# A change to a kernel

A Trainium2 kernel in raw Bass. Each change is traced through the code before it is run; then its result is given, and at the end why.

## The inputs

From the reference program:

~~~python
D_MODEL = 1024
BATCH = 1
SEQ = 128
DEPTH = 2
DEC_BATCH = 1
DEC_SEQ = 512
PAST_LEN = 128
GRID_W = 64
HEAD_DIM = 64
N_RET_HEADS = 8
N_NA_HEADS = 8
RET_WIDTH = N_RET_HEADS * HEAD_DIM
NA_WIDTH = N_NA_HEADS * HEAD_DIM
MIX_WIDTH = RET_WIDTH + NA_WIDTH
IN_WIDTH = 4 * RET_WIDTH + 3 * NA_WIDTH
D_FF = 2816
CONV_W = 3
CHUNK = 128
NA_KH_MAX = 8
NA_KW = 16
NA_QB = 16
NA_KB = 2 * NA_KW
ATTN_QBLOCK = 128
ROPE_BASE = 10000.0
EPS = 1e-6
NEG_INF = -1e9
kernel_name = "hymba_retention_natten_prefix_dit"
_drawn_inputs = setup_inputs
def setup_inputs(seed: int = 0) -> dict:
    key = jax.random.key(seed)
    ks = jax.random.split(key, 24)
    f32 = jnp.float32
    def nrm(k, shape, scale):
        return scale * jax.random.normal(k, shape, f32)
    decay_base = jnp.log(jnp.power(2.0, 5.0 + jnp.arange(N_RET_HEADS, dtype=f32)) - 1.0)
    return {
        'x_prompt': nrm(ks[0], (BATCH, SEQ, D_MODEL), 1.0),
        'x_sample': nrm(ks[1], (DEC_BATCH, DEC_SEQ, D_MODEL), 1.0),
        'c': nrm(ks[2], (DEC_BATCH, D_MODEL), 1.0),
        'cache_na_k': nrm(ks[3], (DEC_BATCH, DEPTH, PAST_LEN, N_NA_HEADS, HEAD_DIM), 1.0),
        'cache_na_v': nrm(ks[4], (DEC_BATCH, DEPTH, PAST_LEN, N_NA_HEADS, HEAD_DIM), 1.0),
        'state_ret_fwd': nrm(ks[5], (DEC_BATCH, DEPTH, N_RET_HEADS, HEAD_DIM, HEAD_DIM), 0.5),
        'state_ret_bwd': nrm(ks[6], (DEC_BATCH, DEPTH, N_RET_HEADS, HEAD_DIM, HEAD_DIM), 0.5),
        'c_ctx': nrm(ks[7], (D_MODEL,), 1.0),
        'ada_w': nrm(ks[8], (DEPTH, D_MODEL, 6 * D_MODEL), 0.5 * D_MODEL ** -0.5),
        'ada_b': nrm(ks[9], (DEPTH, 6 * D_MODEL), 0.02),
        'g_pre_mix': 1.0 + nrm(ks[10], (DEPTH, D_MODEL), 0.05),
        'g_post_mix': 1.0 + nrm(ks[11], (DEPTH, D_MODEL), 0.05),
        'g_pre_ffn': 1.0 + nrm(ks[12], (DEPTH, D_MODEL), 0.05),
        'g_post_ffn': 1.0 + nrm(ks[13], (DEPTH, D_MODEL), 0.05),
        'w_in': nrm(ks[14], (DEPTH, D_MODEL, IN_WIDTH), D_MODEL ** -0.5),
        'ret_decay_fwd': decay_base + nrm(ks[15], (DEPTH, N_RET_HEADS), 0.1),
        'ret_decay_bwd': decay_base + nrm(ks[16], (DEPTH, N_RET_HEADS), 0.1),
        'na_rpb': nrm(ks[17], (DEPTH, N_NA_HEADS, 2 * NA_KH_MAX - 1, 2 * NA_KW - 1), 0.5),
        'w_out': nrm(ks[18], (DEPTH, MIX_WIDTH, D_MODEL), MIX_WIDTH ** -0.5),
        'w_up': nrm(ks[19], (DEPTH, D_MODEL, 2 * D_FF), D_MODEL ** -0.5),
        'conv_w': nrm(ks[20], (DEPTH, CONV_W, 2 * D_FF), CONV_W ** -0.5),
        'conv_b': nrm(ks[21], (DEPTH, 2 * D_FF), 0.02),
        'w_down': nrm(ks[22], (DEPTH, D_FF, D_MODEL), D_FF ** -0.5),
    }
def setup_inputs(seed=0):
    import zlib
    import numpy as np
    out = dict(_drawn_inputs(seed))
    spreads = {}
    factors = {'state_ret_fwd': 8.0, 'state_ret_bwd': 8.0, 'conv_b': 5.187}
    for name, (base, spread) in spreads.items():
        noise = np.random.default_rng([zlib.crc32(name.encode()), seed]).standard_normal(out[name].shape)
        drawn = base * np.exp(spread * noise) if base else spread * noise
        out[name] = jnp.asarray(drawn.astype(out[name].dtype))
    for name, factor in factors.items():
        out[name] = (out[name] * factor).astype(out[name].dtype)
    return out
~~~

## The kernel

This version passes the check below. Parts that the changes do not touch are left out, as marked.

~~~python
from contextlib import ExitStack
import numpy as np
import concourse.bass as bass
from concourse import mybir
F32 = mybir.dt.float32
F32R = mybir.dt.float32r
F16 = mybir.dt.float16
ACT = mybir.ActivationFunctionType
ALU = mybir.AluOpType
AX = mybir.AxisListType
P = 128
D = 1024
DEPTH = 2
CTX = 128
LAT = 512
TOK = CTX + LAT
NT = TOK // P
# ... lines 18 to 20 left out
DH = 64
H = 8
HP = H // 2
F = 2816
KD = D // P
KF = F // P
W = 512
NB_IN = 7
W_IN_COL = [0, 1, 2, 3, 6, 4, 5]
EPS = 1e-6
NEG = -1e9
BIG = 3.0e38
SCALE = DH ** -0.5
CB = 16
NQB = GRID_W // CB
DIST = 7 * P
SLOTS = 4
ADA = 6 * KD
ADA_FIRST = 2 * KD
G_IN = NB_IN * 4
# ... lines 41 to 45 left out
BIAS_ROUND = 12
GS = ADA + GW
ROUNDS = GS // SLOTS
# ... lines 49 to 51 left out
LEAD_ROUNDS = ADA_FIRST // SLOTS
S_OUT0 = NB_IN * 8
S_UP0 = S_OUT0 + G_OUT + 4
S_DOWN0 = S_UP0 + G_UP
S_HALF = (G_DOWN + ADA_FIRST) // 2
assert GS % SLOTS == 0 and GW % SLOTS == 0 and S_HALF % SLOTS == 0 and S_DOWN0 + 2 * S_HALF == GS
assert S_UP0 % SLOTS == 0 and W_UP0 % SLOTS == 0 and ADA_FIRST + 4 * NB_IN + 4 == ADA
# ... lines 59 to 65 stand in the diff
def stream_ada(col):
    if col < ADA_FIRST:
# ... lines 68 to 74 stand in the diff
NBIAS = 5
def key_blocks(jb):
# ... lines 77 to 83 left out
def build(nc, t):
    with ExitStack() as ctx:
        def sem(name):
            return ctx.enter_context(nc.semaphore(name))
        def sb(name, shape, dt=F32, stack=ctx):
            return stack.enter_context(nc.sbuf_tensor(name, shape, dt))
        x = sb("x", [P, NT, D])
# ... lines 91 to 93 left out
        ident = sb("ident", [P, P])
        rope = sb("rope", [P, 2, NT - 1, DH])
        dist = sb("dist", [P, DIST], F16)
        qpos = sb("qpos", [P, 2, LAT], F16)
        kpos = sb("kpos", [P, 2])
        masks = sb("masks", [P, NBIAS, CB])
        cond = sb("cond", [P, 2, D])
        ada_sq = sb("ada_sq", [P, D])
        par = sb("par", [P, NPAR])
        mod = sb("mod", [P, ADA, 2])
        gain = sb("gain", [P, KD, 2])
# ... lines 105 to 108 left out
        lgp = sb("lgp", [P, 2, HP])
        kdec = sb("kdec", [P, 2, H])
        st0 = sb("st0", [P, 2, HP, DH])
        ctx_kT = sb("ctx_kT", [P, HP, P])
# ... lines 113 to 127 left out
        aT_hi = sb("aT_hi", [P, KD, TOK], F32R)
        with ExitStack() as s:
            y_ffn = sb("y_ffn", [P, NT, W], F32, s)
            zt_ffn = sb("zt_ffn", [P, D], F32, s)
        aT_lo = sb("aT_lo", [P, KD, TOK], F32R)
        with ExitStack() as s:
            qT = sb("qT", [P, HP, TOK], F32, s)
# ... lines 135 to 138 left out
            kT = sb("kT", [P, HP, TOK], F32, s)
            vt = sb("vt", [P, NT, H, DH], F32, s)
            sg = sb("sg", [P, NT, W], F32, s)
# ... lines 142 to 151 left out
            with ExitStack() as s2:
# ... lines 153 to 155 left out
                with ExitStack() as s3:
                    oT = sb("oT", [P, HP, TOK], F32, s3)
# ... lines 158 to 161 left out
        with ExitStack() as s:
# ... lines 163 to 165 left out
            zt = sb("zt", [P, D], F32, s)
            gb_mix = sb("gb_mix", [P, 2, D], F32, s)
            sq_mix = sb("sq_mix", [P, D], F32, s)
        with ExitStack() as s:
            m = sb("m", [P, KF, TOK], F32, s)
            cv = sb("cv", [P, 4, TOK], F32, s)
            gb_ffn = sb("gb_ffn", [P, 2, D], F32, s)
            sq_ffn = sb("sq_ffn", [P, W], F32, s)
        bank = [ctx.enter_context(nc.psum_tensor(f"bank{i}", [P, 512], F32)) for i in range(8)]
        CTX_BANK = (4, 7)
        PER, PRIME, LEAD = {}, {}, {}
        def counted(name, per, prime=0, lead=0):
# ... lines 178 to 183 stand in the diff
        raw_full = [counted(f"raw_full{i}", 16 * ROUNDS, 0, 16 * LEAD_ROUNDS) for i in range(SLOTS)]
        raw_free = [counted(f"raw_free{i}", ROUNDS, 1, LEAD_ROUNDS) for i in range(SLOTS)]
        ada_part = counted("ada_part", ADA, 0, ADA_FIRST)
# ... lines 187 to 192 left out
        mod_done = counted("mod_done", 5)
# ... lines 194 to 200 left out
        norm_tp = counted("norm_tp", 2 * KD)
        norm_mod = counted("norm_mod", 2 * KD)
        norm_hi = counted("norm_hi", 2 * KD)
        norm_lo = counted("norm_lo", 2 * KD)
        in_done = counted("in_done", NB_IN * (NT - 1))
# ... lines 206 to 209 left out
        qk_T = counted("qk_T", 4 * NT)
# ... lines 211 to 216 left out
        qf_exp = counted("qf_exp", HP)
        qf_done = counted("qf_done", HP)
# ... lines 219 to 221 left out
        ret_oT = counted("ret_oT", HP + 1)
# ... lines 223 to 233 left out
        mix_lo = counted("mix_lo", 2 * NT)
# ... lines 235 to 245 left out
        gb_done = counted("gb_done", 8)
# ... lines 247 to 261 left out
        primed = sem("primed")
# ... lines 263 to 267 left out
        def at(s_, layer, n):
            return layer * PER[s_] + (n + PRIME[s_] + LEAD[s_])
        def full(s, layer):
            return raw_full[s % SLOTS], at(raw_full[s % SLOTS], layer, 16 * (s // SLOTS + 1))
        def freed(s, layer):
            return raw_free[s % SLOTS], at(raw_free[s % SLOTS], layer, s // SLOTS + 1)
# ... lines 274 to 282 left out
        def qk_bank(b, tt):
# ... lines 284 to 299 stand in the diff
                    rnd = r if layer is None else sp_.snap(layer * ROUNDS + r + LEAD_ROUNDS)
                    for s in range(SLOTS):
# ... lines 302 to 308 stand in the diff
                                 (dec[:, 0, :], t["dec_f"][lay].to_broadcast([P, H])),
                                 (dec[:, 1, :], t["dec_b"][lay].to_broadcast([P, H])),
# ... lines 311 to 313 left out
                    sp_.dma_start(dst, src).then_inc(par_in, 16)
                stream(layer, 0, BIAS_ROUND)
                sp_.dma_start(bias_raw[:], t["bias"][lay].rearrange("o p n -> p (o n)")).then_inc(bias_in, 16)
                sp_.wait_ge(st_done, at(st_done, layer, 1))
                sp_.dma_start(t["st"][lay].rearrange("o p n -> (o p) n"), stt[:]).then_inc(kv_out, 16)
                sp_.wait_ge(in_copied, at(in_copied, layer, 3 * NT))
                sp_.dma_start(t["nv"][lay].rearrange("o p n -> (o p) n"), vn[:, 0, :]).then_inc(kv_out, 16)
                sp_.dma_start(vt[:, 0, :, 0:DH], vn[:, 0, :].rearrange("p (h d) -> p h d", h=H)).then_inc(v_moved, 16)
                for r in range(ROWS):
                    tt, p0 = 1 + r // 2, GRID_W * (r % 2)
                    for jb in range(NQB):
# ... lines 325 to 334 stand in the diff
                sp_.dma_start(dst, x[:, tt, :]).then_inc(y_out, 16)
            sp_.wait_ge(y_out, 16 * NT)
            sp_.wait_ge(kv_out, 16 * 3 * DEPTH)
        @block.gpsimd
        def _(pool):
            for n, (s_, k) in enumerate((s_, k) for s_, k in PRIME.items() if k):
                pool.memset(prime[:, n:n + 1], 0.0).then_inc(s_, k)
            pool.memset(eps[:], EPS).then_inc(primed, 1)
            with pool.Fori(0, DEPTH) as layer:
                pool.wait_ge(bias_in, at(bias_in, layer, 16))
                for e_, part in enumerate([1, 0, 1, 2, 1]):
                    pool.tensor_tensor(
                        bias[:, :, e_, :].rearrange("p h (r c) -> p h r c", c=CB),
                        bias_raw[:].rearrange("p (h r) k -> p h r k", h=H)[:, :, :, part * CB:(part + 1) * CB],
                        masks[:, e_, :].unsqueeze(1).unsqueeze(1).to_broadcast([P, H, ROWS, CB]),
# ... lines 350 to 375 left out
        def blk(ap):
            return ap.rearrange("p (a q) -> p a q", a=4)
        def grid(ap, jb):
            return ap.rearrange("p (r c) -> p r c", c=GRID_W)[:, :, CB * jb:CB * (jb + 1)]
        def tap(i, c, j):
# ... lines 381 to 389 stand in the diff
                act.wait_ge(w_used, at(w_used, layer, g - 3))
                act.activation(w_hi[:, g % 4, 0:n], raw[:, s % 4, 0:n], ACT.Copy).then_inc(hi_done, 1)
            def pre_norm(w, layer):
                for tt in range(NT):
# ... lines 394 to 397 left out
                    act.activation(std[:, tt:tt + 1], ssq[:, 0, tt:tt + 1], ACT.Sqrt, bias=eps[:],
                                   scale=1.0 / D).then_inc(pre_std, 1)
# ... lines 400 to 402 left out
                for k in range(KD):
                    i = KD * w + k
                    act.wait_ge(norm_mod, at(norm_mod, layer, i + 1))
                    act.activation(aT_hi[:, k, :], tf[:, k % 2, :], ACT.Copy).then_inc(norm_hi, 1)
                for g in range(first + 2, first + 4):
                    split_hi(g, layer)
            def toe_table(h, layer):
                if h >= 2:
                    act.wait_ge(ret_p, at(ret_p, layer, 5 * (h - 1)))
                act.activation(toe[:, h % 2, :], dist[:], ACT.Copy, scale=lg[:, 0, h:h + 1]).then_inc(toe_lin, 1)
                act.wait_ge(toe_min, at(toe_min, layer, h + 1))
                act.activation(toe[:, h % 2, :], toe[:, h % 2, :], ACT.Exp).then_inc(toe_exp, 1)
            def query_decay(a, layer):
                if a >= 2:
                    act.wait_ge(ret_av, at(ret_av, layer, 10 * (a - 1)))
                act.activation(qf[:, a % 2, 0, :], qpos[:, 0, :], ACT.Exp, scale=lgp[:, 0, a:a + 1])
                act.activation(qf[:, a % 2, 1, :], qpos[:, 1, :], ACT.Exp,
# ... lines 420 to 423 left out
            def qk_evac(b, layer):
                dst = qT if b in (0, 5) else kT
# ... lines 426 to 429 left out
                for tt in range(NT):
                    act.wait_ge(qk_tp, at(qk_tp, layer, NT * qk_blocks.index(b) + tt + 1))
                    src = blk(bank[qk_bank(b, tt)][:])
                    if b < 2 or tt == 0:
                        act.activation(dst[:, :, tt * P:(tt + 1) * P], src, ACT.Copy, scale=scale).then_inc(qk_T, 1)
                        continue
                    for i in range(2):
                        i_ = act.activation(
                            dst[:, :, P:TOK].rearrange("p a (j r c) -> p a j r c", j=NQB, r=ROWS)[:, :, :, 2 * tt - 2 + i, :],
                            src.rearrange("p a (i j c) -> p a i j c", i=2, j=NQB)[:, :, i, :, :], ACT.Copy, scale=scale)
                    i_.then_inc(qk_T, 1)
            def gate_rows(w, layer):
                gb = gb_ffn if w else gb_mix
                for i in range(4):
                    act.wait_ge(gb_mm, at(gb_mm, layer, 4 * w + i + 1))
                    act.activation(gb[:, i // 2, (i % 2) * W:(i % 2 + 1) * W], bank[GB_BANKS[i]][:],
                                   ACT.Copy).then_inc(gb_done, 1)
            def half_squares(w, n, layer):
                for tt in range(NT):
# ... lines 449 to 454 left out
                    if n == 1:
                        act.wait_ge(y_base, at(y_base, layer, w + 1))
                        act.activation(std[:, tt:tt + 1], ssq[:, 1, tt:tt + 1], ACT.Sqrt, bias=base[:, tt:tt + 1],
                                       scale=1.0 / D).then_inc(post_std, 1)
            with act.Fori(0, DEPTH) as the_layer:
# ... lines 460 to 463 left out
                for b in range(NB_IN):
# ... lines 465 to 469 left out
                    if b == 3:
                        act.wait_ge(lg_step, at(lg_step, layer, LG_ALL))
                        for d in range(2):
                            i_ = act.activation(kdec[:, d, :], lg[:, d, :], ACT.Exp, scale=kpos[:, d:d + 1])
# ... lines 474 to 476 left out
                    for tt in range(NT):
# ... lines 478 to 480 left out
                        src = bank[in_bank(b, tt)][:]
                        if b == 3:
                            act.activation(sg[:, tt, :], src, ACT.Silu).then_inc(in_copied, 1)
                            continue
                        if b == 2:
                            act.activation(vt[:, tt, :, 0:DH], src.rearrange("p (h d) -> p h d", h=H),
                                           ACT.Copy).then_inc(in_copied, 1)
                        else:
                            act.activation((vn if b == 4 else tm)[:, tt, :], src, ACT.Copy).then_inc(in_copied, 1)
                    split_hi(4 * (b + 1) + 3, layer)
                    if b == 3:
                        layer = stage(act, the_layer)
                        for h in range(H):
                            if h + 1 < H:
                                toe_table(h + 1, layer)
                            if h % 2 == 0 and h // 2 + 1 < HP:
# ... lines 497 to 499 left out
                        pair_out(HP - 1, layer)
                        act.activation(oT[:, :, LAT:TOK], blk(bank[4][:]), ACT.Copy).then_inc(ret_oT, 1)
# ... lines 502 to 511 left out
                                           scale=1.0 / DH).then_inc(gn_std, 1)
                qk_evac(6, layer)
# ... lines 514 to 520 stand in the diff
                    if i < NU:
                        jb, h = UNITS[i]
# ... lines 523 to 537 left out
                    if i % 8 == 5 and i >= 8:
                        jb = i // 8 - 1
                        act.wait_ge(na_av, at(na_av, layer, H * (jb + 1)))
                        src = blk(bank[5 + jb % 2][:])
                        if jb == NQB:
                            act.activation(aT_hi[:, HP:KD, 0:P], src, ACT.Copy).then_inc(mix_hi, 1)
                        else:
                            for a in range(HP):
                                e_ = act.activation(grid(aT_hi[:, HP + a, P:TOK], jb),
                                                    src[:, a, :].rearrange("p (r c) -> p r c", c=CB), ACT.Copy)
# ... lines 548 to 553 stand in the diff
                split_hi(W_OUT0 + 7, layer)
                half_squares(0, 1, layer)
                layer = stage(act, the_layer)
                pre_norm(1, layer)
                with act.Fori(0, KF // 2) as j:
                    def gate_silu(c):
                        act.wait_ge(conv_done, at(conv_done, layer, 4 * j + c + 1))
                        act.activation(cv[:, c, :], cv[:, c, :], ACT.Silu).then_inc(silu_done, 1)
                    for c in range(4):
# ... lines 563 to 569 left out
                        act.activation(w_hi[:, c, :], raw[:, c, :], ACT.Copy).then_inc(hi_done, 1)
# ... lines 571 to 577 stand in the diff
                        split_hi(W_DOWN0 + gi + 2, layer)
                    n, i = divmod(gi, len(DOWN_KT))
# ... lines 580 to 584 left out
                    if gi == len(DOWN_KT):
                        half_squares(1, 0, layer)
# ... lines 587 to 594 stand in the diff
                dve.tensor_tensor(w_lo[:, g % 4, 0:n], raw[:, s % 4, 0:n], w_hi[:, g % 4, 0:n].bitcast(F32),
                                  ALU.subtract).then_inc(raw_free[s % 4], 1)
            def ada_products(col, src, slot, start):
                dve.tensor_tensor_reduce(ada_sq[:], src, cond[:, 0, :], 1.0, start, ALU.mult, ALU.add,
                                         mod[:, col, 0:1]).then_inc(ada_part, 1)
                dve.tensor_tensor_reduce(src, src, cond[:, 1, :], 1.0, start, ALU.mult, ALU.add,
                                         mod[:, col, 1:2]).then_inc(raw_free[slot], 1)
            def ada(col, layer):
                s = stream_ada(col)
                dve.wait_ge(*full(s, layer))
                n = col - ADA_FIRST if col >= ADA_FIRST else col + ADA - ADA_FIRST
                dve.wait_ge(ada_part, at(ada_part, layer, n))
                ada_products(col, raw[:, s % 4, :], s % 4, 0.0 if col < ADA_FIRST else par[:, C_AB + col:C_AB + col + 1])
            def times_gain(f0, c0, plus):
                return dve.scalar_tensor_tensor(mod[:, f0:f0 + KD, :], mod[:, f0:f0 + KD, :], plus,
                                                par[:, c0:c0 + KD].unsqueeze(2).to_broadcast([P, KD, 2]),
                                                ALU.add, ALU.mult)
            def pre_norm(w, layer):
                for tt in range(NT):
# ... lines 614 to 617 left out
                    dve.tensor_scalar(diag[:, tt, :], ident[:], rstd[:, tt:tt + 1], None, ALU.mult).then_inc(diag_done, 1)
                if w == 0:
                    dve.tensor_tensor(mod[:, 0:ADA_FIRST, :], mod[:, 0:ADA_FIRST, :],
                                      par[:, C_AB:C_AB + ADA_FIRST].unsqueeze(2).to_broadcast([P, ADA_FIRST, 2]),
                                      ALU.add).then_inc(mod_done, 1)
                    dve.wait_ge(mod_done, at(mod_done, layer, 1))
                    times_gain(KD, C_GM, 1.0).then_inc(mod_done, 1)
                    dve.wait_ge(mod_done, at(mod_done, layer, MOD_PRE))
                else:
                    dve.wait_ge(mod_done, at(mod_done, layer, MOD_ALL))
                sh = 3 * KD * w
# ... lines 629 to 631 left out
                for k in range(KD + 1):
                    i = KD * w + k
                    if k < KD:
                        dve.wait_ge(norm_tp, at(norm_tp, layer, i + 1))
                        if k >= 2:
                            dve.wait_ge(norm_lo, at(norm_lo, layer, i - 1))
                        dve.tensor_scalar(tf[:, k % 2, 0:CTX], bank[CTX_BANK[k % 2]][:, 0:P],
                                          mod[:, sh + KD + k, 0:1], mod[:, sh + k, 0:1], ALU.mult, ALU.add)
                        dve.tensor_scalar(tf[:, k % 2, CTX:TOK], bank[5 + k % 2][:],
                                          mod[:, sh + KD + k, 1:2], mod[:, sh + k, 1:2], ALU.mult,
                                          ALU.add).then_inc(norm_mod, 1)
                    if k >= 1:
                        dve.wait_ge(norm_hi, at(norm_hi, layer, i))
                        dve.tensor_tensor(aT_lo[:, k - 1, :], tf[:, (k - 1) % 2, :], aT_hi[:, k - 1, :].bitcast(F32),
                                          ALU.subtract).then_inc(norm_lo, 1)
# ... lines 647 to 694 left out
            def rotate(b, layer):
                for tt in range(NT):
# ... lines 697 to 706 left out
                    src = ps_[:].rearrange("p (h g e f) -> p h g e f", h=H, g=2, e=2)
# ... lines 708 to 729 left out
            def decay_queries(a, layer):
                dve.wait_ge(qf_exp, at(qf_exp, layer, a + 1))
                dve.tensor_tensor(qf[:, a % 2, :, :], qf[:, a % 2, :, :],
                                  qT[:, a, P:TOK].unsqueeze(1).to_broadcast([P, 2, LAT]), ALU.mult).then_inc(qf_done, 1)
# ... lines 734 to 759 left out
            def group_norm(layer):
                for i in range(NT):
# ... lines 762 to 768 left out
                    dve.tensor_tensor(xc[:, tt, :].rearrange("p (h d) -> p h d", h=H), o,
                                      gn[:, 1, tt, :].unsqueeze(2).to_broadcast([P, H, DH]),
# ... lines 771 to 776 left out
                for i in range(NT):
# ... lines 778 to 783 left out
                    dve.tensor_tensor(x3, x3, gn[:, 3, tt, :].unsqueeze(2).to_broadcast([P, H, DH]),
                                      ALU.mult).then_inc(gn_step, 1)
                    dve.wait_ge(gn_step, at(gn_step, layer, n + 2))
                    dve.tensor_tensor(sg[:, tt, :], xc[:, tt, :], sg[:, tt, :], ALU.mult).then_inc(ret_done, 1)
            def post_norm(w, layer):
                gb, y, z = (gb_ffn, y_ffn, zt_ffn) if w else (gb_mix, y_mix, zt)
                dve.wait_ge(gb_done, at(gb_done, layer, 4 * w + 4))
                for tt in range(NT):
# ... lines 792 to 797 left out
                    src = bank[tt if w else out_bank[1][tt]][:]
                    dve.scalar_tensor_tensor(z[:, 0:W], y[:, tt, :], rstd[:, tt:tt + 1], gb[:, c, 0:W],
                                             ALU.mult, ALU.mult).then_inc(post_y, 1)
                    dve.scalar_tensor_tensor(z[:, W:D], src, rstd[:, tt:tt + 1], gb[:, c, W:D],
# ... lines 802 to 804 left out
            def first_half(w, layer):
                y = y_ffn if w else y_mix
                for tt in range(NT):
                    dve.wait_ge(y_sq, at(y_sq, layer, 2 * NT * w + tt + 1))
# ... lines 809 to 814 stand in the diff
                if col:
# ... lines 816 to 821 stand in the diff
                lg_in = dec[:].rearrange("p a h -> p (a h)")
# ... lines 823 to 826 left out
                for b in range(NB_IN):
                    layer = stage(dve, the_layer)
# ... lines 829 to 837 stand in the diff
                    if b == 2:
                        decays(layer)
                    if b == 3:
                        toe_lower(0, layer)
# ... lines 842 to 861 stand in the diff
                dve.wait_ge(kv_out, at(kv_out, layer, 48))
                for i in range(NU + 6):
                    if i < NU:
# ... lines 865 to 873 left out
                        else:
# ... lines 875 to 877 left out
                                                     -1.0, BIG, ALU.add, ALU.min, cmax[:, i % 4, 1:2]).then_inc(na_c, 1)
# ... lines 879 to 884 stand in the diff
                        sum_, r_ = esum[:, u % 4, 0:1], 2 * u
# ... lines 886 to 895 left out
                    if i % 8 == 5 and i >= 8:
                        jb = i // 8 - 1
                        dve.wait_ge(mix_hi, at(mix_hi, layer, NT + jb + 1))
                        src = blk(bank[5 + jb % 2][:])
                        if jb == NQB:
                            dve.tensor_tensor(aT_lo[:, HP:KD, 0:P], src, aT_hi[:, HP:KD, 0:P].bitcast(F32),
                                              ALU.subtract).then_inc(mix_lo, 1)
                        else:
                            for a in range(HP):
                                i_ = dve.tensor_tensor(grid(aT_lo[:, HP + a, P:TOK], jb),
                                                       src[:, a, :].rearrange("p (r c) -> p r c", c=CB),
                                                       grid(aT_hi[:, HP + a, P:TOK].bitcast(F32), jb), ALU.subtract)
                            i_.then_inc(mix_lo, 1)
# ... lines 909 to 937 left out
                for gi in range(G_DOWN):
                    if 2 <= gi and gi + 2 < G_DOWN:
                        n, i = divmod(gi + 2, len(DOWN_KT))
                        if i >= 4:
                            ada(ADA_FIRST // 2 * n + i - 4, layer)
# ... lines 943 to 950 left out
                        first_half(1, layer)
# ... lines 952 to 958 stand in the diff
                return pe.matmul(out, lh, rh, start=False, stop=stop)
            def pre_norm_tp(w, layer):
                for k in range(KD):
                    i = KD * w + k
                    if k == 0:
                        pe.wait_ge(diag_done, at(diag_done, layer, NT * w + NT))
                    if k >= 2:
                        pe.wait_ge(norm_mod, at(norm_mod, layer, i - 1))
# ... lines 967 to 972 left out
            def qk_transposes(b, tts, layer):
# ... lines 974 to 978 left out
                for tt in tts:
                    n = NT * qk_blocks.index(b) + tt
                    if tt >= 2:
                        pe.wait_ge(qk_T, at(qk_T, layer, n - 1))
                    out = bank[qk_bank(b, tt)]
                    for a in range(HP):
                        i_ = pe.transpose(out[:, a * P:(a + 1) * P], tm[:, tt, a * P:(a + 1) * P], ident[:])
                    i_.then_inc(qk_tp, 1)
            def bank_free(b, tt, layer):
                if b == 0:
                    if tt == 4:
                        pe.wait_ge(norm_mod, at(norm_mod, layer, KD))
# ... lines 991 to 1003 left out
                if tt < 2 and b - 2 in qk_blocks:
                    pe.wait_ge(qk_T, at(qk_T, layer, NT * qk_blocks.index(b - 2) + NT))
                n = NT * b + tt - 7
                if b == 1 and tt < 2:
                    pe.wait_ge(norm_mod, at(norm_mod, layer, KD))
# ... lines 1009 to 1012 left out
            def in_granule(b, q, layer):
                g = 4 * b + q
                pe.wait_ge(*freed(stream_of(g), layer))
                for tt in range(NT):
# ... lines 1017 to 1019 left out
                    for kk in range(2):
                        k = 2 * q + kk
                        if b == 0 and tt == 0:
                            pe.wait_ge(norm_lo, at(norm_lo, layer, k + 1))
# ... lines 1024 to 1061 left out
            def retention(layer):
# ... lines 1063 to 1076 left out
                pe.wait_ge(ret_oT, at(ret_oT, layer, HP + 1))
                for i in range(NT):
                    for a in range(HP):
                        i_ = pe.transpose(bank[i][:, a * P:(a + 1) * P], oT[:, a, i * P:(i + 1) * P], ident[:])
# ... lines 1081 to 1101 left out
            def na_transposes(u, layer):
# ... lines 1103 to 1106 left out
                for i in range(n):
                    i_ = pe.transpose(bank[3 + u % 2][:, i * P:(i + 1) * P], sp[:, u % 4, i * P:(i + 1) * P], ident[:])
                i_.then_inc(na_t, 1)
            def na_values(u, layer):
# ... lines 1111 to 1114 left out
                if h == 0 and jb >= 2:
                    pe.wait_ge(mix_lo, at(mix_lo, layer, NT + jb - 1))
# ... lines 1117 to 1122 left out
                i_.then_inc(na_av, 1)
            def gate_rows(w, layer):
# ... lines 1125 to 1130 stand in the diff
            with pe.Fori(0, DEPTH) as the_layer:
                layer = stage(pe, the_layer)
                pre_norm_tp(0, layer)
                for b in range(NB_IN):
# ... lines 1135 to 1147 left out
                        retention(stage(pe, the_layer))
                qk_transposes(6, range(NT), layer)
# ... lines 1150 to 1167 stand in the diff
                        na_values(i - 4, layer)
                layer = stage(pe, the_layer)
# ... lines 1170 to 1181 stand in the diff
                            i_ = mm3(bank[tt][:], aT_hi[:, k, tok], aT_lo[:, k, tok],
                                     w_hi[:, g % 4, kk * W:(kk + 1) * W], w_lo[:, g % 4, kk * W:(kk + 1) * W],
                                     k == 0, k == KD - 1)
# ... lines 1185 to 1188 left out
                for tt in range(NT):
# ... lines 1190 to 1193 left out
                    for q in range(4):
                        g = W_OUT0 + 4 + q
                        if tt == 0:
                            pe.wait_ge(*freed(stream_of(g), layer))
                        for kk in range(2):
                            k = 2 * q + kk
                            i_ = mm3(bank[out_bank[1][tt]][:], aT_hi[:, k, tok], aT_lo[:, k, tok],
                                     w_hi[:, g % 4, kk * W:(kk + 1) * W], w_lo[:, g % 4, kk * W:(kk + 1) * W],
                                     k == 0, k == KD - 1)
# ... lines 1203 to 1205 left out
                        i_.then_inc(y_done, 1)
# ... lines 1207 to 1217 stand in the diff
                                pe.matmul(out, wl, aT_hi[:, k, tok], start=k == 0, stop=False)
                            for out, tok in outs:
                                pe.matmul(out, wh, aT_lo[:, k, tok], start=False, stop=False)
                            for out, tok in outs:
# ... lines 1222 to 1228 stand in the diff
                        s = stream_down(i)
                        pe.wait_ge(raw_free[s % 4], at(raw_free[s % 4], layer, S_HALF // 4 * n + (s // 4 + 1)))
                        pe.wait_ge(mlo_done, at(mlo_done, layer, KF * n + (kts[-1] + 1)))
                        for tt in range(NT):
# ... lines 1233 to 1240 stand in the diff
                                i_ = mm3(bank[tt][:], m_hi[:, q, tok], m_lo[:, q, tok],
# ... lines 1242 to 1252 left out
def constants():
# ... lines 1254 to 1262 left out
    rope = np.stack([cos.reshape(LAT, DH), sin.reshape(LAT, DH)])
    rope = rope.reshape(2, NT - 1, P, DH).transpose(2, 0, 1, 3)
    p = np.arange(P)
    dist = np.arange(DIST)[None, :] - 3 * P - p[:, None]
    i = np.arange(LAT)
    qpos = np.broadcast_to(np.stack([i + 1, LAT - i])[None], (P, 2, LAT))
    kpos = np.stack([P - 1 - p, p], 1)
# ... lines 1270 to 1276 left out
    masks = np.where(ok, 0.0, NEG)
    return {n: np.ascontiguousarray(v, dtype=np.float16 if n in ("dist", "qpos") else f) for n, v in
            dict(ident=np.eye(P), rope=rope, dist=dist, qpos=qpos, kpos=kpos, masks=masks).items()}
def layout(inp):
    a = constants()
    f = np.float32
    a["xp"], a["xs"] = inp["x_prompt"][0], inp["x_sample"][0]
    a["cond"] = np.stack([inp["c_ctx"], inp["c"][0]]).reshape(1, 2 * D)
    par = np.zeros((DEPTH, NPAR, P), f)
    lead = np.zeros((ADA_FIRST, P, 1024), f)
    stream = np.zeros((DEPTH, GS, P, 1024), f)
# ... lines 1288 to 1338 left out
~~~

## The check

Each version is built for the chip and then run in the instruction-level simulator with its race detector on. The run must end, and the outputs must be finite and agree with the reference within bounds. A version can fail by a data race, a semaphore race, a deadlock, NaN or inf, wrong values, a read of memory that it has not written, or a refusal by the build. The simulator fills memory that was never written with NaN and refuses most reads of bytes that still belong to an earlier tile.

## Change 1, to the kernel above

~~~diff
--- before.py
+++ after.py
@@ -59,7 +59,7 @@
 def stream_in(b, q):
     return 8 * b + (q if q < 2 else q + 2)
 def stream_out(q):
-    return S_OUT0 + q + (4 if q >= 4 else 0)
+    return S_OUT0 + q + 2 * min(q // 2, 2)
 def stream_down(q):
     n, i = divmod(q, len(DOWN_KT))
     return S_DOWN0 + S_HALF * n + (i if i < 4 else 2 * i - 3)
@@ -68,7 +68,7 @@
         n, i = divmod(col, ADA_FIRST // 2)
         return S_DOWN0 + S_HALF * n + 4 + 2 * i
     b, q = divmod(col - ADA_FIRST, 4)
-    return 8 * b + (q + 2 if q < 2 else q + 4) if b < NB_IN else S_OUT0 + 4 + q
+    return 8 * b + (q + 2 if q < 2 else q + 4)
 C_TAP, C_CB, C_AB, C_GM, C_GF, C_PM, C_PF = 0, 132, 176, 224, 232, 240, 248
 NPAR = 256
 UNITS = [(jb, h) for jb in range(NQB + 1) for h in range(H)]
@@ -178,6 +178,7 @@
             s_ = sem(name)
             PER[s_], PRIME[s_], LEAD[s_] = per, prime, lead
             return s_
+        cond_in = sem("cond_in")
         const_in = sem("const_in")
         y_out = sem("y_out")
         cond_silu = sem("cond_silu")
@@ -284,16 +285,13 @@
             return (NT * (b + 2) + tt % 2) % 7
         qk_blocks = [0, 1, 5, 6]
         GB_BANKS = [5, 6, 7, 4]
+        MIX_BANKS = [3, 4, 5, 6, 3]
         NA_BANKS = [0, 1, 2, 7]
         RET_BANKS = [5, 6, 7, 2, 3]
         out_bank = [[0, 1, 2, 3, 4], [5, 6, 7, 0, 1]]
         @block.sync
         def _(sp_):
-            for dst, src in [(ident[:], t["ident"]), (rope[:], t["rope"]), (dist[:], t["dist"]), (qpos[:], t["qpos"]),
-                             (kpos[:], t["kpos"]), (masks[:], t["masks"]),
-                             (cond[:].rearrange("p c d -> p (c d)"), t["cond"].to_broadcast([P, 2 * D])),
-                             (x[:, 0, :], t["xp"]), (x[:, 1:NT, :], t["xs"].rearrange("(i p) d -> p i d", p=P))]:
-                sp_.dma_start(dst, src).then_inc(const_in, 16)
+            sp_.dma_start(cond[:].rearrange("p c d -> p (c d)"), t["cond"].to_broadcast([P, 2 * D])).then_inc(cond_in, 16)
             sp_.wait_ge(primed, 1)
             def stream(layer, first, last):
                 with sp_.Fori(first, last) as r:
@@ -302,7 +300,12 @@
                         src = t["stream"][s, bass.ds(rnd, 1), :, :].rearrange("o p n -> p (o n)")
                         sp_.wait_ge(raw_free[s], rnd + 1)
                         sp_.dma_start(raw[:, s, :], src).then_inc(raw_full[s], 16)
-            stream(None, 0, LEAD_ROUNDS)
+            stream(None, 0, 1)
+            for dst, src in [(ident[:], t["ident"]), (rope[:], t["rope"]), (dist[:], t["dist"]), (qpos[:], t["qpos"]),
+                             (kpos[:], t["kpos"]), (masks[:], t["masks"]),
+                             (x[:, 0, :], t["xp"]), (x[:, 1:NT, :], t["xs"].rearrange("(i p) d -> p i d", p=P))]:
+                sp_.dma_start(dst, src).then_inc(const_in, 16)
+            stream(None, 1, LEAD_ROUNDS)
             with sp_.Fori(0, DEPTH) as layer:
                 lay = bass.ds(layer, 1)
                 for dst, src in [(par[:], t["par"][lay].rearrange("o p n -> p (o n)")),
@@ -325,10 +328,10 @@
                         sp_.dma_start(vt[CB * r:CB * (r + 1), 1 + jb, :, 0:DH],
                                       vn[p0 + CB * jb:p0 + CB * (jb + 1), tt, :].rearrange("p (h d) -> p h d", h=H)
                                       ).then_inc(v_moved, 16)
-                stream(layer, BIAS_ROUND, BIAS_ROUND + 3)
+                stream(layer, BIAS_ROUND, BIAS_ROUND + 4)
                 sp_.wait_ge(in_copied, at(in_copied, layer, 4 * NT + 1))
                 sp_.dma_start(t["nk"][lay].rearrange("o p n -> (o p) n"), tm[:, 0, :]).then_inc(kv_out, 16)
-                stream(layer, BIAS_ROUND + 3, ROUNDS)
+                stream(layer, BIAS_ROUND + 4, ROUNDS)
             for tt in range(NT):
                 sp_.wait_ge(x_done, DEPTH * 2 * NT + NT + tt + 1)
                 dst = t["yp"] if tt == 0 else t["ys"][(tt - 1) * P:tt * P, :]
@@ -381,9 +384,10 @@
             return par[:, bass.ds(2 * j + (C_TAP + (i * 2 + c % 2) * KF + c // 2), 1)]
         @block.scalar
         def _(act):
-            act.wait_ge(const_in, 16 * 9)
+            act.wait_ge(cond_in, 16)
+            act.activation(cond[:], cond[:], ACT.Silu).then_inc(cond_silu, 1)
+            act.wait_ge(const_in, 16 * 8)
             act.wait_ge(primed, 1)
-            act.activation(cond[:], cond[:], ACT.Silu).then_inc(cond_silu, 1)
             def split_hi(g, layer):
                 s, n = stream_of(g), width(g)
                 act.wait_ge(*full(s, layer))
@@ -514,7 +518,7 @@
                 layer = stage(act, the_layer)
                 for tt in range(NT):
                     act.wait_ge(mix_tp, at(mix_tp, layer, tt + 1))
-                    act.activation(aT_hi[:, 0:HP, tt * P:(tt + 1) * P], blk(bank[3 + tt % 2][:]),
+                    act.activation(aT_hi[:, 0:HP, tt * P:(tt + 1) * P], blk(bank[MIX_BANKS[tt]][:]),
                                    ACT.Copy).then_inc(mix_hi, 1)
                 layer = stage(act, the_layer)
                 for i in range(NU + 6):
@@ -548,6 +552,7 @@
                             e_.then_inc(mix_hi, 1)
                 layer = stage(act, the_layer)
                 gate_rows(0, layer)
+                gate_rows(1, layer)
                 for g in range(W_OUT0 + 4, W_OUT0 + 7):
                     split_hi(g, layer)
                 half_squares(0, 0, layer)
@@ -571,7 +576,6 @@
                         if c == 2:
                             gate_silu(1)
                     gate_silu(3)
-                gate_rows(1, layer)
                 layer = stage(act, the_layer)
                 for gi in range(G_DOWN):
                     if 2 <= gi and gi + 2 < G_DOWN:
@@ -587,8 +591,6 @@
                 half_squares(1, 1, layer)
         @block.vector
         def _(dve):
-            dve.wait_ge(const_in, 16 * 9)
-            dve.wait_ge(primed, 1)
             def split_lo(g, layer):
                 s, n = stream_of(g), width(g)
                 dve.wait_ge(hi_done, at(hi_done, layer, g + 1))
@@ -809,6 +811,7 @@
                     dve.tensor_copy(y[:, tt, :], bank[tt][:]).then_inc(y_copied, 1)
                 dve.wait_ge(y_sq, at(y_sq, layer, 2 * NT * w + NT))
                 dve.tensor_scalar(base[:], ssq[:, 0, :], 1.0 / D, EPS, ALU.mult, ALU.add).then_inc(y_base, 1)
+            dve.wait_ge(primed, 1)
             dve.wait_ge(cond_silu, 1)
             for col in range(ADA_FIRST):
                 dve.wait_ge(raw_full[col % 4], 16 * (col // 4 + 1))
@@ -816,6 +819,7 @@
                     dve.wait_ge(ada_part, col)
                 ada_products(col, raw[:, col % 4, :], col % 4, 0.0)
             dve.wait_ge(raw_free[(ADA_FIRST - 1) % 4], 1 + LEAD_ROUNDS)
+            dve.wait_ge(const_in, 16 * 8)
             with dve.Fori(0, DEPTH) as the_layer:
                 layer = stage(dve, the_layer)
                 dve.wait_ge(par_in, at(par_in, layer, 96))
@@ -829,9 +833,8 @@
                     col = ADA_FIRST + 4 * (b + 1)
                     split_lo(4 * (b + 1), layer)
                     split_lo(4 * (b + 1) + 1, layer)
-                    if b + 1 < NB_IN:
-                        ada(col, layer)
-                        ada(col + 1, layer)
+                    ada(col, layer)
+                    ada(col + 1, layer)
                     split_lo(4 * (b + 1) + 2, layer)
                     if b < 2:
                         rotate(b, layer)
@@ -842,20 +845,17 @@
                         toe_diagonal(0, layer)
                         decay_queries(0, layer)
                     split_lo(4 * (b + 1) + 3, layer)
-                    for i in range(0 if b + 1 == NB_IN else 2, 4):
-                        ada(col + i, layer)
+                    if b + 1 < NB_IN:
+                        ada(col + 2, layer)
+                        ada(col + 3, layer)
                     if b == 3:
                         retention(stage(dve, the_layer))
                         group_norm(stage(dve, the_layer))
-                dve.wait_ge(*freed(stream_ada(ADA - 1), layer))
-                times_gain(4 * KD, C_GF, 1.0).then_inc(mod_done, 1)
-                times_gain(2 * KD, C_PM, 0.0).then_inc(mod_done, 1)
-                times_gain(5 * KD, C_PF, 0.0).then_inc(mod_done, 1)
                 layer = stage(dve, the_layer)
                 for tt in range(NT):
                     dve.wait_ge(mix_hi, at(mix_hi, layer, tt + 1))
                     dst = (slice(None), slice(0, HP), slice(tt * P, (tt + 1) * P))
-                    dve.tensor_tensor(aT_lo[dst], blk(bank[3 + tt % 2][:]), aT_hi[dst].bitcast(F32),
+                    dve.tensor_tensor(aT_lo[dst], blk(bank[MIX_BANKS[tt]][:]), aT_hi[dst].bitcast(F32),
                                       ALU.subtract).then_inc(mix_lo, 1)
                 layer = stage(dve, the_layer)
                 dve.wait_ge(bias_done, at(bias_done, layer, NBIAS))
@@ -879,6 +879,13 @@
                             dve.wait_ge(na_c, at(na_c, layer, i + 1))
                             dve.tensor_tensor(nmax[:, i % 4:i % 4 + 1], cmax[:, i % 4, 0:1], cmax[:, i % 4, 1:2],
                                               ALU.min).then_inc(na_m, 1)
+                    if i in (10, 20):
+                        ada(ADA - 3 + i // 10, layer)
+                    if i == 30:
+                        dve.wait_ge(*freed(stream_ada(ADA - 1), layer))
+                        times_gain(4 * KD, C_GF, 1.0).then_inc(mod_done, 1)
+                        times_gain(2 * KD, C_PM, 0.0).then_inc(mod_done, 1)
+                        times_gain(5 * KD, C_PF, 0.0).then_inc(mod_done, 1)
                     if 1 <= i <= NU:
                         u = i - 1
                         n = P * (1 + len(key_blocks(UNITS[u][0])[0]))
@@ -952,7 +959,7 @@
                 post_norm(1, layer)
         @block.tensor
         def _(pe):
-            pe.wait_ge(const_in, 16 * 9)
+            pe.wait_ge(const_in, 16 * 8)
             def mm3(out, lh, ll, rh, rl, start, stop):
                 pe.matmul(out, ll, rh, start=start, stop=False)
                 pe.matmul(out, lh, rl, start=False, stop=False)
@@ -1125,6 +1132,8 @@
                 for i in range(4):
                     c, n = i // 2, i % 2
                     for f in range(4):
+                        if w and f == 0:
+                            pe.wait_ge(gb_done, at(gb_done, layer, i + 1))
                         v_ = mod[:, (5 if w else 2) * KD + 4 * n + f, c:c + 1].to_broadcast([P, P])
                         i_ = pe.matmul(bank[GB_BANKS[i]][:, f * P:(f + 1) * P], v_, ident[:], start=True, stop=True)
                     i_.then_inc(gb_mm, 1)
@@ -1150,18 +1159,21 @@
                 layer = stage(pe, the_layer)
                 for tt in range(NT):
                     pe.wait_ge(ret_done, at(ret_done, layer, NT))
-                    if tt >= 2:
-                        pe.wait_ge(mix_lo, at(mix_lo, layer, tt - 1))
+                    if tt == 2:
+                        pe.wait_ge(qk_T, at(qk_T, layer, 4 * NT))
+                    if tt == 4:
+                        pe.wait_ge(mix_lo, at(mix_lo, layer, 1))
                     for a in range(HP):
-                        i_ = pe.transpose(bank[3 + tt % 2][:, a * P:(a + 1) * P], sg[:, tt, a * P:(a + 1) * P], ident[:])
+                        i_ = pe.transpose(bank[MIX_BANKS[tt]][:, a * P:(a + 1) * P], sg[:, tt, a * P:(a + 1) * P], ident[:])
                     i_.then_inc(mix_tp, 1)
                 layer = stage(pe, the_layer)
                 pe.wait_ge(qk_T, at(qk_T, layer, 4 * NT))
-                pe.wait_ge(mix_lo, at(mix_lo, layer, NT))
                 pe.wait_ge(v_moved, at(v_moved, layer, PER[v_moved]))
                 for i in range(NU + 4):
                     if i < NU:
                         na_scores(i, layer)
+                    if i == 3:
+                        pe.wait_ge(mix_lo, at(mix_lo, layer, NT))
                     if 3 <= i < NU + 3:
                         na_transposes(i - 3, layer)
                     if i >= 4:
@@ -1170,12 +1182,13 @@
                 pe.wait_ge(mix_lo, at(mix_lo, layer, 2 * NT))
                 pe.wait_ge(mod_done, at(mod_done, layer, MOD_ALL))
                 gate_rows(0, layer)
+                gate_rows(1, layer)
                 for q in range(4):
                     g = W_OUT0 + q
                     pe.wait_ge(*freed(stream_of(g), layer))
                     for tt in range(NT):
                         if q == 0 and tt == 4:
-                            pe.wait_ge(gb_done, at(gb_done, layer, 4))
+                            pe.wait_ge(gb_done, at(gb_done, layer, 8))
                         tok = slice(tt * P, (tt + 1) * P)
                         for kk in range(2):
                             k = 2 * q + kk
@@ -1207,11 +1220,12 @@
                 layer = stage(pe, the_layer)
                 pre_norm_tp(1, layer)
                 with pe.Fori(0, KF // 2) as j:
-                    pe.wait_ge(norm_lo, at(norm_lo, layer, 2 * KD))
                     for c in range(4):
                         pe.wait_ge(raw_free[c], at(raw_free[c], layer, j + (S_UP0 // 4 + 1)))
                         pe.wait_ge(conv_done, at(conv_done, layer, 4 * j + c - 3))
                         for k in range(KD):
+                            if c == 0:
+                                pe.wait_ge(norm_lo, at(norm_lo, layer, KD + k + 1))
                             wh, wl = w_hi[:, c, k * P:(k + 1) * P], w_lo[:, c, k * P:(k + 1) * P]
                             outs = ((bank[c][:, 0:TH], slice(0, TH)), (bank[4 + c][:, 0:TH], slice(TH, TOK)))
                             for out, tok in outs:
@@ -1222,7 +1236,6 @@
                                 i_ = pe.matmul(out, wh, aT_hi[:, k, tok], start=False, stop=k == KD - 1)
                         i_.then_inc(w_used, 1)
                 pe.wait_ge(conv_done, at(conv_done, layer, G_UP))
-                gate_rows(1, layer)
                 layer = stage(pe, the_layer)
                 with pe.Fori(0, 2) as n:
                     for i, kts in enumerate(DOWN_KT):
@@ -1233,8 +1246,6 @@
                             if i == 0:
                                 pe.wait_ge(y_copied, at(y_copied, layer, NT * n + (tt + 1)))
                                 pe.wait_ge(y_sq, at(y_sq, layer, NT * n + (NT + tt + 1)))
-                            if i == 0 and tt == 4:
-                                pe.wait_ge(gb_done, at(gb_done, layer, 8))
                             for kk, kt in enumerate(kts):
                                 q = kt % 4
                                 tok = slice(tt * P, (tt + 1) * P)
~~~

### Trace

1. Hunks in order.
- `stream_out`, `stream_ada`: stream slots 56..67.
- New semaphore `cond_in`.
- `MIX_BANKS = [3,4,5,6,3]`.
- Sync: cond DMA first, one lead round, eight constant DMAs, then lead rounds 1..3.
- Sync: the nk DMA moves from after round 14 to after round 15.
- ACT: Silu on `cond_in`; `const_in` 16*8; mix copies use `MIX_BANKS`; `gate_rows(1)` moves up beside `gate_rows(0)`.
- DVE: the start waits move; ada 46 and 47 and three `times_gain` move into the NA loop; mix subtracts use `MIX_BANKS`.
- PE: `const_in` 16*8; `gate_rows` gains a `gb_done` wait; mix transposes wait for `qk_T` and `mix_lo` 1; `mix_lo` NT moves to i == 3; `gb_done` 8 replaces 4; the up loop's `norm_lo` wait becomes per k; the old `gate_rows(1)` and its `gb_done` wait in the down loop go.

2. Is the stream map still one to one? `S_OUT0` = 56. `stream_out(0..7)` = 56, 57, 60, 61, 64, 65, 66, 67. `stream_ada(44..47)` with b = 7 gives 58, 59, 62, 63. Together they cover 56..67 once each. The host layout lines are left out; whether they call these functions is not printed.

3. Does DVE free each slot in stream order? At b = 6, col = 44: `split_lo(28)`, `split_lo(29)`, ada 44 and 45, `split_lo(30)`, `split_lo(31)` free 56, 57, 58, 59, 60, 61. Then `ada(ADA - 3 + i // 10)` gives 46 at i = 10 and 47 at i = 20, streams 62 and 63. Each `raw_free` rises in order. The `ada_part` wait for col 46 is n = 30, met by cols 16..45.

4. Can sync hang? Streams 60 and 61 need 56 and 57 freed, which DVE does early in b = 6; 62 and 63 need ada 44 and 45. None needs nk. nk then waits for `in_copied` 4*NT+1, and DVE's `kv_out` 48 wait comes after its b loop. Round 16 needs 60..63 freed, the last at i = 20, and its consumers follow the NA loop. Moving nk later also keeps b = 6 from depending on it for stream 60. No cycle.

5. Are the gains formed from complete columns? i == 30 waits on `freed(stream_ada(ADA - 1))`, the second product of col 47. VectorE is a strict FIFO, and this completion follows the earlier products. `mod_done` reaches 5 before PE's `MOD_ALL` wait.

6. Startup: does anyone use constants early? The list has eight entries, matching 16*8. The lead products read only raw and cond; `cond_silu` and `raw_full` cover the inputs. DVE waits for `primed` before incrementing `raw_free` and for `const_in` before the layer loop. Pool reads `masks` after `bias_in` with no `const_in` wait. The bias DMA follows sync's wait on `raw_free` for rounds after the lead, increments DVE makes only past `const_in`. That chain orders masks.

7. Mix banks. For b = 6, `(NT * (b + 2) + tt % 2) % 7` is 5 or 6, so banks 5 and 6 hold QK transposes until ACT evacuates them. `if tt == 2: pe.wait_ge(qk_T, ... 4 * NT)` precedes the first write of bank 5; tt = 3 writes 6 after it. tt = 4 reuses bank 3 after `mix_lo` 1, and DVE's subtract itself waited for `mix_hi` 1, so both readers are finished.

8. NA start. `na_scores(0..3)` run before `mix_lo` NT, but on `NA_BANKS` 0, 1, 2, 7, disjoint from 3..6. The wait at i == 3 stands before `na_transposes(0)` on bank 3 and before `na_values(0)` at i = 4 on bank 5. DVE's mix subtracts do not need any score, so the wait ends.

9. Gate rows. The second call writes bank 5 at i = 0 after `gb_done` 1, bank 6 after 2, bank 7 after 3, bank 4 after 4; ACT copies in the same order. tt = 4 of the output product waits for 8. For SBUF, `gb_ffn` now becomes live earlier. It lies after `m` (56320 bytes) and `cv` (10240) in its scope, offset 66560. The printed mix-scope buffers zt, gb_mix and sq_mix come to 16 KiB; y_mix of 10 KiB would still be far below. Lines 163 to 165 are left out. The attention scope is dead once PE has passed `mix_lo` 2*NT. The down loop's bank 4 is still covered by `conv_done` G_UP.

10. Up loop. Removed: `pe.wait_ge(norm_lo, at(norm_lo, layer, 2 * KD))` at each j. Added for c == 0: `norm_lo` KD+k+1. As for the SBUF operands, norm_lo KD+k+1 means `aT_lo[:, k]` is written, and DVE waited `norm_hi` for it, so both halves are ready. What else did the old wait hold back? The PSUM writes: for c = 0 the outputs are `bank[c]` = bank 0 and `bank[4 + c]` = bank 4.

11. Bank 4 in `pre_norm(1)`: DVE reads `bank[CTX_BANK[k % 2]][:, 0:P]` with `CTX_BANK = (4, 7)`, so k = 0, 2, 4, 6 use bank 4. PE's waits by hand, i = 8+k:
- k = 2 waits `norm_mod` 9, meaning k = 0 is read.
- k = 6 waits 13, meaning k = 4 is read.
- k = 7 waits 14, meaning k = 5 is read.

After k = 7, no printed wait says that k = 6 was read, which would be `norm_mod` 15. PE then enters j = 0, c = 0, k = 0, waits `norm_lo` 9 (aT_lo for k = 0, long met), and issues a start=True matmul into `bank[4][:, 0:TH]`.

12. Could the two other waits close it? `conv_done` at 4j+c-3 = -3 is already met from before this layer's up phase. `raw_free[0]` at S_UP0//4+1 = 18 is the release of stream 68, the first up granule. ACT's `pre_norm` prints `range(first + 2, first + 4)` after its k loop, leaving `first` and `first + 1` for the unprinted lines before it; DVE's lines 629 to 631 have the same place and size. The per-k wait in `in_granule(0, 0)`, which also waits for `freed`, fits that placement. So this release most likely precedes DVE's k loop. Lines 967 to 972 sit inside the transposes' k loop, and before k = 7 only a different wait from the printed one would help.

13. The timing is close: with k = 5 read, DVE subtracts k = 4, then reads banks 4 and 6 for k = 6, while PE only transposes k = 7 and goes on. Nothing orders DVE's bank 4 read before PE's write. Matmuls complete in order only among themselves. The same hazard at w = 0 is guarded by `if tt == 4: pe.wait_ge(norm_mod, at(norm_mod, layer, KD))` in `bank_free`; the up loop has no such line. The Trainium skill's PSUM page says that TensorE writing and VectorE reading one bank and quadrant together is a collision, and that software must guard it. Banks 5 to 7 are reached only at c = 1..3, after c = 0 has waited norm_lo 16.

14. Weighing: streams, startup, mix banks, gate rows and the moved modulation work close. The fault is the unordered pair on bank 4 in layer 0: DVE's k = 6 read against the first up matmul. It involves no endless wait, so the race detector should report it before values are compared. The remaining doubt is the unprinted position of the first up granule's `split_lo`. The forecast is a data race.

Verdict before the run: it fails with a data race (chance of passing: 8 in 100).

### Result

The version failed with a data race.

~~~text
PsumBankConflict: PSUM bank conflict (core 0): DVE READ(bank4) and the earlier PE WRITE(bank4) both use PSUM bank 4, partitions 0-31, and nothing orders them: the earlier instruction is PE instruction #1764 and engine DVE is only synchronized with PE instructions through #1747.
Prior Instruction I-7827 :  PE Matmult out=[dt.float32@bank4_set:[[512, 128], [1, 320]]] in=[dt.float32r@aT_hi_set+960:[[5120, 128], [1, 320]], dt.float32r@w_hi_set+128:[[4096, 128], [1, 128]]] start_tensor_calc=False stop_tensor_calc=False tile_size=(128, 128) tile_position=(0, 0) 
Current Instruction I-4453 : DVE TensorScalarPtr wait:S[norm_lo]>=R[DVE_tmp_4433] out=[dt.float32@tf_set:[[1280, 128], [1, 128]]] in=[dt.float32@bank4_set:[[512, 128], [1, 128]], dt.float32@mod_set+76:[[96, 128], [1, 1]], dt.float32@mod_set+60:[[96, 128], [1, 1]]] op0=AluOpType.mult reverse0=False op1=AluOpType.add reverse1=False apply_transpose=False is_tensor_scalar_addr=False is_scalar_tensor_tensor=False is_tensor_tensor_scan=False negate_second_output=False 
~~~

## Trying a fix

Steps 10, 11 and 13 found it. `mod_set+76` and `+60` give k = 6 at w = 1 for DVE I-4453; `aT_hi_set+960` with `w_hi_set+128` gives c = 0, k = 1 for PE I-7827. A repair must supply `norm_mod` KD + 7 before the first up matmul.

~~~diff
--- before.py
+++ after.py
@@ -1220,4 +1220,5 @@
                 layer = stage(pe, the_layer)
                 pre_norm_tp(1, layer)
+                pe.wait_ge(norm_mod, at(norm_mod, layer, 2 * KD - 1))
                 with pe.Fori(0, KF // 2) as j:
                     for c in range(4):
~~~

`norm_mod` 15 completes after DVE has read banks 4 and 5 for k = 6. The k = 7 reads are of banks 7 and 6, which PE writes only at c = 3 and c = 2, after `norm_lo` 16. The uncounted sixteenth increment follows on the same engine. DVE needs only transposes already issued, so no cycle arises. The per-k wait stays. The remaining risk is a later fault around the early `gate_rows(1)` or in layer 1. Chance of passing: 88 in 100.

The patched version passed the check.

The pass confirms that the added wait removes the reported conflict and that no later fault fails the check; the patched version was not run on a chip. The patch cures the fault and keeps the change. It gives up only the overlap of the first up matmuls with DVE's k = 6 reads and the subtract for k = 4 before them: the wait before the k = 7 transposes already held PE until the k = 5 reads were done. In "DVE needs only transposes already issued" the "only" is false: DVE also waits for ACT's `norm_hi`, but ACT needs nothing later from PE there. The "must" in "A repair must supply `norm_mod` KD + 7" is too strict: `norm_lo` KD + 7 would order the read too, because DVE's subtract for k = 6 waits for ACT's copy, which waits for `norm_mod` KD + 7.

## Why change 1 failed

The rule that decides the case is from the Trainium skill's PSUM page and the message: two engines on one bank and quadrant must be ordered. Before the change, the wait for 2 * KD ahead of every up matmul supplied that order. By that page, on a chip accesses that overlap in time raise a collision error and give wrong reads, and a write before the read destroys the transposed data.

The trace in hindsight. Steps 10 to 13 decided it, by listing what the removed `norm_lo` wait also protected.

Step 13 is false in "reads banks 4 and 6 for k = 6": `bank[5 + k % 2]` is bank 5 there; bank 6 belongs to k = 7.

Step 6 is false in "increments DVE makes only past `const_in`": the first round after the lead waits for 4+1 = 5, which the prime and the four lead increments supply. From the next round (6) it holds, so `masks` stays ordered.

Step 14 says "layer 0" and "the first up matmul"; the message names the k = 1 matmul and no layer. The k = 0 matmuls into bank 4 come before it and are just as unordered, so the pair that the step names is a conflict too.

Step 12 rested on unprinted lines for the first up granule; the result settles that doubt. Steps 2 and 9 also left unprinted parts open, and the patched version's pass answers both for the check.

To carry over. When a wait for a whole phase is split into per-column waits for operands, list the PSUM banks that the phase's reader still holds, and find for each the wait that orders its last read before the first new matmul into that bank.
